# A change to a kernel

A Trainium2 kernel in raw Bass. Each change is traced through the code before it is run; then its result is given, and at the end why.

## The inputs

From the reference program:

~~~python
D_MODEL = 1024
BATCH = 1
SEQ = 256
DEPTH = 2
GRID_W = 64
CTX_LEN = 256
N_MIXERS = 3
N_MOD = 9
FFN_HIDDEN = 256 * ((8 * D_MODEL + 767) // 768)
FFN_RESIDUAL = 0.5
DN_HEAD_DIM = 128
DN_HEADS = D_MODEL // DN_HEAD_DIM
DN_CONV = 5
DN_CHUNK = 64
SWA_HEAD_DIM = 64
SWA_HEADS = D_MODEL // SWA_HEAD_DIM
SWA_KV_HEADS = SWA_HEADS // 4
WINDOW = 128
ATTN_BLOCK = 128
RET_HEADS = 4
RET_QK_DIM = D_MODEL // RET_HEADS
RET_V_DIM = 2 * RET_QK_DIM
RET_CHUNK = 128
ROPE_BASE = 10000.0
EPS = 1e-6
DEPTH_2 = 1
MEM_LEN = 256
NEG_INF = -1e30
CONV_DIM = D_MODEL
CONV_KERNEL = 31
SSD_INNER = 2 * D_MODEL
SSD_HEAD_DIM = 64
SSD_HEADS = SSD_INNER // SSD_HEAD_DIM
SSD_GROUPS = 4
SSD_STATE = 128
SSD_CONV = 4
SSD_CHUNK = 128
SSD_XBC = SSD_INNER + 2 * SSD_GROUPS * SSD_STATE
ATTN_HEADS = 16
ATTN_KV_HEADS = 4
ATTN_HEAD_DIM = 64
ATTN_DIM = ATTN_HEADS * ATTN_HEAD_DIM
ATTN_KV_DIM = ATTN_KV_HEADS * ATTN_HEAD_DIM
ATTN_WINDOW = 128
REL_BUCKETS = 32
REL_MAX_DIST = 128
XATTN_HEADS = 4
def setup_inputs(seed=0):
    out = dict(first_inputs(seed))
    for name, value in second_inputs(seed + 1).items():
        if name != "x":
            out[name + "_2"] = value
    return out
def setup_inputs(seed=0):
    import zlib
    import numpy as np
    out = dict(_drawn_inputs(seed))
    spreads = {}
    factors = {'norm_g': 5.744,
     'dn_o_gain': 8.0,
     'swa_q_gain': 8.0,
     'swa_k_gain': 8.0,
     'swa_sink': 8.0,
     'rel_table_2': 28.777,
     'norm_mix_2': 4.604,
     'gate_bias_2': 31.88,
     'conv_dw_b_2': 31.827,
     'conv_ln_g_2': 39.525,
     'conv_ln_b_2': 184.73,
     'ssd_conv_b_2': 32.759,
     'ssd_D_2': 200.0,
     'ssd_norm_g_2': 30.564,
     'attn_q_norm_2': 8.0,
     'attn_k_norm_2': 8.0,
     'attn_sinks_2': 200.0,
     'norm_xattn_2': 8.0,
     'norm_mem_2': 8.0,
     'xattn_q_norm_2': 8.0,
     'xattn_k_norm_2': 8.0,
     'norm_mlp_2': 14.176}
    for name, (base, spread) in spreads.items():
        noise = np.random.default_rng([zlib.crc32(name.encode()), seed]).standard_normal(out[name].shape)
        drawn = base * np.exp(spread * noise) if base else spread * noise
        out[name] = __import__('jax').numpy.asarray(drawn.astype(out[name].dtype))
    for name, factor in factors.items():
        out[name] = (out[name] * factor).astype(out[name].dtype)
    return out
~~~

## The kernel

This version passes the check below. Parts that the changes do not touch are left out, as marked.

~~~python
from contextlib import ExitStack
import concourse.bass as bass
from concourse import mybir
F32 = mybir.dt.float32
F32R = mybir.dt.float32r
ACT = mybir.ActivationFunctionType
ALU = mybir.AluOpType
AX_X = mybir.AxisListType.X
P = 128
D = 1024
KT = D // P
CTX, LAT = 256, 256
TOK = CTX + LAT
FFN = 2816
FT = FFN // P
# ... lines 16 to 18 left out
LANDS, SLOTS = 3, 4
# ... lines 20 to 35 left out
    def after(self, *name):
        if name not in self.steps:
            assert not self.counted, f"nothing makes {name}"
            return self.sem, 1
        return self.sem, self.steps[name]
class Feed:
    def __init__(self, plan):
        self.base, self.source = {}, []
        for name, w in plan:
            self.base[name] = len(self.source)
            self.source += [w[u] for u in range(len(w) if isinstance(w, list) else w.shape[0])]
        self.hi_made = self.lo_made = 0
    def unit(self, stream, tile):
        return self.base[stream] + tile // UNIT
    def ahead(self, stream, tiles):
        return min(self.base[stream] + tiles // UNIT + SLOTS, len(self.source))
# ... lines 52 to 61 left out
}
STREAMS = ["w_xv", "w_up00", "w_down00", "w_dn", "w_dn_out", "w_up01", "w_down01", "w_up10", "w_wino", "w_down10",
           "w_swa_k", "w_swa_v", "w_swa_q", "w_swa_out", "w_up11", "w_down11",
           "w_glu", "w_gate", "w_k", "w_v", "w_q", "w_z", "w_dt", "w_xbc", "w_attn_out", "w_conv_out", "w_ssd_out", "w_xk", "w_mix",
           "w_xq", "w_xo", "w_mlp_up", "w_mlp_down"]
GROUPED, PLAIN = 9, 4
# ... lines 68 to 74 stand in the diff
        n *= s
    return n
class Kit:
    def __init__(self, nc, ctx, dram, steps, counted):
        self.nc, self.dram, self.counted = nc, dram, counted
        sem = lambda name: ctx.enter_context(nc.semaphore(name))
        self.PE, self.AC, self.DV, self.PO = (
            Progress(sem(name), steps.setdefault(name, {}), counted)
            for name in ("pe_done", "act_done", "dve_done", "pool_done"))
        self.landed = [sem(f"weights_landed_{n}") for n in range(LANDS)]
# ... lines 85 to 89 left out
        self.early_mem_landed, self.v_stored, self.v_loaded, self.sum_begun, self.sum_added = [sem(f"early_mem_landed_{h}") for h in range(2)], sem("v_stored"), sem("v_loaded"), [sem(f"sum_begun_{m}") for m in range(4)], [sem(f"sum_added_{m}") for m in range(4)]
        f = lambda name, *shape, dtype=F32: ctx.enter_context(nc.sbuf_tensor(name, [P, *shape], dtype))
        self.X = f("residual", KT, TOK)
        self.W = f("weights_landing", LANDS, 1024)
        self.WH, self.WL = (f(n, SLOTS, 1024, dtype=F32R) for n in ("weights_hi", "weights_lo"))
        self.B = [ctx.enter_context(nc.psum_tensor(f"bank{b}", [P, BANK], F32)) for b in range(4)]
# ... lines 96 to 107 left out
        self.mod, self.scale, self.gate = f("mod", 288), f("scale", 2, 3, 16), f("gate", 2, 3, 16)
# ... lines 109 to 111 left out
        self.sums = nc.dram_tensor(f"sums{int(counted)}", [4, GROUPED, P, 1024], F32, kind="Internal").ap()
        sources = {"w_wino": [self.sums[BLOCKS[b][1], g] if BLOCKS[b][0] else dram["w_quarters"][BLOCKS[b][1], g] for b, g in WINO]}
        self.F = Feed([(n, sources[n] if n in sources else dram[n]) for n in STREAMS])
# ... lines 115 to 120 left out
        at = self.at
# ... lines 122 to 128 left out
        self.ada = [f(f"ada_first{u}", 32 + 8 * u, 2048) for u in range(ADA_FIRST)]
# ... lines 130 to 176 left out
        self.cme, self.st = f("ssd_cme", 10, 3, 2, P), f("ssd_st", 15, 2, P)
# ... lines 178 to 187 left out
def feed_act(k, act, limit):
    F = k.F
    while F.hi_made < limit:
        u = F.hi_made
        act.wait_ge(k.landed[u % LANDS], 16 * (u // LANDS + 1))
        if u >= SLOTS:
            act.wait_ge(*k.PE.after("unit used", u - SLOTS))
        k.nc.scalar.activation(k.WH[:, u % SLOTS, :], k.W[:, u % LANDS, :], ACT.Copy).then_inc(*k.AC.mark(("unit hi", u)))
        F.hi_made += 1
def feed_pool(k, pool, limit):
    F = k.F
    while F.lo_made < limit:
        u = F.lo_made
        pool.wait_ge(*k.AC.after("unit hi", u))
        k.nc.gpsimd.tensor_tensor(k.WL[:, u % SLOTS, :], k.W[:, u % LANDS, :], k.WH[:, u % SLOTS, :].bitcast(F32),
                                  ALU.subtract).then_inc(*k.PO.mark(("unit lo", u)))
        F.lo_made += 1
# ... lines 205 to 209 left out
def tile_parts(k, pe, stream, tile, width=P):
    per = 1024 // width
    u, at = k.F.base[stream] + tile // per, tile % per * width
# ... lines 213 to 215 left out
def linear(k, pe, st, stream, n_tiles, depth, x, tokens, freed, ready=None, first=1, beside=None, banks=4):
    nc = k.nc
    def one(n, d):
        t = d * first + n if n < first else n * depth + d
        w = tile_parts(k, pe, stream, t)
        mm = three(nc, k.B[n % banks][:, 0:tokens], w, x(d), d == 0, d == depth - 1)
        names = []
        if t % UNIT == UNIT - 1:
            names.append(("unit used", k.F.unit(stream, t)))
        if d == depth - 1:
            names.append((st, "acc", n))
        if names:
            mm.then_inc(*k.PE.mark(*names))
    def begin(n):
        if freed(n) is not None:
            pe.wait_ge(*freed(n))
    for n in range(first):
        begin(n)
    for d in range(depth):
        if ready is not None and ready(d) is not None:
            pe.wait_ge(*ready(d))
        for n in range(first):
            one(n, d)
    for n in range(first):
        if beside is not None:
            beside(n)
    for n in range(first, n_tiles):
        begin(n)
        for d in range(depth):
            one(n, d)
        if beside is not None:
            beside(n)
def half_tokens(c):
    return slice(c * CTX, (c + 1) * CTX)
def linear_halves(k, pe, st, stream, n_tiles, depth, x, freed, norm, beside=None):
# ... lines 251 to 262 left out
    def begin(n):
        if freed(n) is not None:
            pe.wait_ge(*freed(n))
# ... lines 266 to 288 left out
    for n in range(4, n_tiles):
# ... lines 290 to 300 left out
        if beside is not None:
            beside(n)
SUMS_AT = 3
LATE = {"norm01": (KT - 1,), "norm02": (KT - 2, KT - 1), "norm10": (KT - 1,), "norm11": (KT - 1,)}
def half_sums_pe(k, pe, norm, c):
    late = LATE[norm]
    pe.wait_ge(*k.DV.after(norm, "sum", late[0] - 1))
    for n in (None,) + late:
        if n is not None:
            pe.wait_ge(*k.AC.after(norm, "sq", n, c))
        src = k.sqs if n is None else k.sq[:, n % 2]
        for at in (2 * c, 2 * c + 1):
            mm = k.nc.tensor.matmul(ck(k.B[4], at), ck(src, at), k.C["ones"], start=n is None and at == 0, stop=n == KT - 1,
                                    skip_group_check=True)
    mm.then_inc(*k.PE.mark((norm, "stat", c)))
def half_spread_pe(k, pe, norm, c):
    pe.wait_ge(*k.DV.after(norm, "r", c))
    if c:
        pe.wait_ge(*k.DV.after(norm, "scaled", KT - 1, 0))
    for at in (2 * c, 2 * c + 1):
        mm = k.nc.tensor.transpose(ck(k.B[5], at), k.rr[:, at:at + 1].to_broadcast([P, P]), k.C["ident"])
# ... lines 322 to 328 stand in the diff
    front = [(n, 0, d) for n in late for d in rest]
    back = [(n, 1, d) for n in late for d in rest]
    pe.wait_ge(*freed(late[0]))
    for n, c, d in order + front:
        if c == 1 and d == 0:
            pe.wait_ge(*k.DV.after(st, "ev", late[0] - 1))
        late_part(k, pe, st, stream, depth, x, norm, n, c, d)
    for at, (n, c, d) in enumerate(back):
# ... lines 337 to 340 left out
        if len(late) > 1 and at == 0:
            pe.wait_ge(*freed(late[1]))
        late_part(k, pe, st, stream, depth, x, norm, n, c, d)
def late_part(k, pe, st, stream, depth, x, norm, n, c, d):
    t = n * depth + d
    w = tile_parts(k, pe, stream, t)
    mm = three(k.nc, late_bank(k, norm, n, c), w, [a[:, half_tokens(c)] for a in x(d)], d == 0 and n == LATE[norm][0], d == depth - 1)
# ... lines 348 to 350 left out
    if d == depth - 1:
# ... lines 352 to 354 left out
def late_act(k, act, norm, stream, parts):
    late, base = LATE[norm], k.F.base[stream]
    rms = lambda c: slice(2 * c, 2 * c + 2)
    def square(n, c):
# ... lines 359 to 361 left out
        k.nc.scalar.activation(k.sq[:, n % 2, half_tokens(c)], k.X[:, n, half_tokens(c)], ACT.Square).then_inc(*k.AC.mark((norm, "sq", n, c)))
    def root(c):
        act.wait_ge(*k.PE.after(norm, "stat", c))
        sums = k.B[4][:].rearrange("p (c t) -> p c t", t=P)[:, rms(c), 0]
        k.nc.scalar.activation(k.rms[:, rms(c)], sums, ACT.Sqrt, scale=1.0 / D, bias=k.C["eps"]).then_inc(*k.AC.mark((norm, "rms", c)))
    def high(d, c):
        act.wait_ge(*k.DV.after(norm, "scaled", d, c))
        if norm == "norm10":
            k.nc.scalar.activation(k.x32[:, d, half_tokens(c)], scaled_at(k, d), ACT.Identity,
                                   bias=parts[c][3](d)).then_inc(*k.AC.mark((norm, "x32", d, c)))
        k.nc.scalar.activation(k.n_hi[:, d, half_tokens(c)], scaled_at(k, d), ACT.Identity,
                               bias=parts[c][3](d)).then_inc(*k.AC.mark((norm, "hi", d, c)))
    feed_act(k, act, base + 2)
    k.nc.scalar.activation(k.rms[:, 95:96], k.C["eps"], ACT.Sqrt)
    for n in late:
        square(n, 0)
    root(0)
    feed_act(k, act, base + 3)
    for d in range(KT):
        if d == 4:
            for n in late:
# ... lines 383 to 385 left out
        high(d, 0)
    feed_act(k, act, base + 4)
    for d in range(KT):
        high(d, 1)
def scaled_at(k, d):
# ... lines 391 to 396 stand in the diff
def late_dve(k, dve, st, norm, gate, parts):
    nc, late = k.nc, LATE[norm]
    def evict(n, c):
        dve.wait_ge(*k.PE.after(st, "acc", late[-1], c))
        x = k.X[:, n, half_tokens(c)]
        nc.vector.scalar_tensor_tensor(x, late_bank(k, norm, n, c), gate(n, c), x, ALU.mult,
                                       ALU.add).then_inc(*k.DV.mark((norm, "ev", n, c)))
# ... lines 404 to 407 left out
    def scaled(d, c):
# ... lines 409 to 412 left out
        nc.vector.scalar_tensor_tensor(scaled_at(k, d), k.X[:, d, half_tokens(c)], parts[c][2](d), k.B[5][:, half_tokens(c)], ALU.mult,
                                       ALU.mult).then_inc(*k.DV.mark((norm, "scaled", d, c)))
    def low(d, c):
        dve.wait_ge(*k.AC.after(norm, "hi", d, c))
        nc.vector.scalar_tensor_tensor(k.n_lo[:, d, half_tokens(c)], scaled_at(k, d), parts[c][3](d),
                                       k.n_hi[:, d, half_tokens(c)].bitcast(F32), ALU.add, ALU.subtract).then_inc(*k.DV.mark((norm, "lo", d, c)))
    for n in late:
# ... lines 420 to 432 left out
def ada_dma(k, eng, u):
    eng.dma_start(k.ada[u][:], k.dram["w_ada"][u]).then_inc(k.ada_landed[u], 16)
def ada_pe(k, pe, u):
    nc = k.nc
    pe.wait_ge(k.ada_landed[u], 16)
    if u >= 4 and u % 4 == 0:
        pe.wait_ge(*k.AC.after("ada piece", u - 1))
# ... lines 440 to 444 left out
    mm.then_inc(*k.PE.mark(("ada acc", u)))
def ada_turn_pe(k, pe, u):
# ... lines 447 to 449 left out
    pe.wait_ge(*k.AC.after("ada piece", u))
    if u >= 4:
        pe.wait_ge(*k.DV.after("ada mod", ada_vector(u - 4)))
    for m in range(2):
        mm = nc.tensor.matmul(k.B[7][:, 8 * m:8 * m + 8], k.pieces[:, m * P:(m + 1) * P], k.C["sel"], start=True, stop=True)
    mm.then_inc(*k.PE.mark(("ada turned", u)))
def ada_act(k, act, u):
    act.wait_ge(*k.PE.after("ada acc", u))
    if u % 4 < 3:
        return
    if u >= 4:
        act.wait_ge(*k.PE.after("ada turned", u - 4))
    k.nc.scalar.activation(k.pieces[:], k.B[6][:, 0:256], ACT.Copy).then_inc(*k.AC.mark(("ada piece", u)))
def ada_dve(k, dve, u):
# ... lines 464 to 467 left out
    dve.wait_ge(*k.PE.after("ada turned", u))
    at = slice(16 * v, 16 * v + 16)
    by_tile = lambda t: t.rearrange("p (j m c) -> p m j c", j=4, m=2)
    nc.vector.tensor_tensor(by_tile(k.mod[:, at]), k.B[7][:, 0:16].rearrange("p (m j c) -> p m j c", m=2, j=4),
                            by_tile(k.C["ada_b"][:, at]), ALU.add).then_inc(*k.DV.mark(("ada mod", v)))
# ... lines 473 to 475 left out
def ada_whole_dve(k, dve, v):
    nc = k.nc
    l, n, j = v // 9, v % 9 // 3, v % 3
    if j:
        dve.wait_ge(*k.DV.after("ada mod", v))
        m = k.mod[:, 16 * v:16 * v + 16]
        if j == 1:
            g = k.C["norm_g"][:, (l * 3 + n) * 16:(l * 3 + n + 1) * 16]
            nc.vector.scalar_tensor_tensor(k.scale[:, l, n, :], m, 1.0, g, ALU.add, ALU.mult).then_inc(*k.DV.mark(("ada scale", l, n)))
# ... lines 485 to 494 stand in the diff
            mm = k.nc.tensor.transpose(k.upper[:, c * D + d * P:c * D + (d + 1) * P],
                                       k.cond32[:, d, c:c + 1].to_broadcast([P, P]), k.C["ident"])
    mm.then_inc(*k.PE.mark((st, "cond rows")))
def rows_dma(k, act, st, p):
    a, b = ROWS[st]
    first = a if p == 0 else min(rows_until(st, p - 2) + ROW_LANDS - 1 if p >= 2 else a + ROW_LANDS - 1, b)
    if st == "mlp00" and p == 0:
        act.wait_ge(k.v_stored, 16)
    for r in range(first, min(rows_until(st, p - 1) + ROW_LANDS - 1 if p else a + ROW_LANDS - 1, b)):
        if r - ROWS_FIRST >= ROW_LANDS:
            act.wait_ge(*k.DV.after("ada row", r - ROW_LANDS))
        act.dma_start(k.row[r % ROW_LANDS][:], k.dram["w_ada_rows"][r - ROWS_FIRST]).then_inc(k.row_landed[r % ROW_LANDS], 16)
# ... lines 507 to 513 stand in the diff
        if r > a:
            dve.wait_ge(*k.DV.after("ada row", r - 1))
        for c in range(2):
            nc.vector.tensor_tensor_reduce(k.row[r % ROW_LANDS][:] if c else k.row_out[:], k.row[r % ROW_LANDS][:], k.upper[:, c * D:(c + 1) * D], 1.0,
                                           k.C["ada_b"][:, 2 * r + c:2 * r + c + 1], ALU.mult, ALU.add,
                                           k.mod[:, 2 * r + c:2 * r + c + 1]).then_inc(
                *k.DV.mark(*([("ada row", r)] if c else []), *([("ada mod", r // KT)] if c and r % KT == KT - 1 else [])))
        if r % KT == KT - 1:
            ada_whole_dve(k, dve, r // KT)
# ... lines 523 to 531 left out
        if not last and st not in QUIET:
            busy_pe(k, 1)
    mm.then_inc(*k.PE.mark((st, "stat", KT - 1)))
def sums_act(k, act, st, d, src, ready):
    tokens = src.shape[-1]
    act.wait_ge(*ready)
    if d >= 3:
# ... lines 539 to 545 stand in the diff
        dve.wait_ge(*k.DV.after(st, "sum", d - 1))
    s, bank = k.sqs[:, 0:tokens], k.B[SUM_BANK.get(st, 7)][:, 0:tokens]
    last = LATE[st][0] - 1 if st in LATE else KT - 2
    k.nc.vector.tensor_tensor(s if d == last else bank, s if d == 1 else bank, k.sq[:, d % 2, 0:tokens],
                              ALU.add).then_inc(*k.DV.mark((st, "sum", d)))
def rms_act(k, act, st, tokens, bank=4):
    act.wait_ge(*k.PE.after(st, "stat", KT - 1))
    n = tokens // P
    sums = k.B[bank][:].rearrange("p (c t) -> p c t", t=P)[:, 0:n, 0]
    k.nc.scalar.activation(k.rms[:, 0:n], sums, ACT.Sqrt, scale=1.0 / D, bias=k.C["eps"]).then_inc(*k.AC.mark((st, "rms")))
QUIET = ("norm00", "norm xattn")
def spread_pe(k, pe, st, tokens, bank=5):
    if st not in QUIET:
# ... lines 559 to 563 left out
    if st not in QUIET:
        busy_pe(k, BUSY[tokens])
BUSY = {TOK: 7, LAT: 4}
def norm_act(k, act, st, work, hi, parts, beside=lambda d: None):
# ... lines 568 to 577 left out
def norm_scaled_dve(k, dve, st, d, src, work, parts, bank=5):
# ... lines 579 to 593 left out
        if d and st in MODULATED:
# ... lines 595 to 599 left out
    if st in MODULATED:
# ... lines 601 to 605 left out
def modulated(k, l, n, first=0):
# ... lines 607 to 619 left out
    if MLPS[st][0] in LATE:
# ... lines 621 to 649 left out
        if st in ROWS:
# ... lines 651 to 657 left out
        at = d if b == "p1" else 4 + d
# ... lines 659 to 666 left out
    F = k.F
    into = {"p1": "X", "p2": "X", "p6": "Y", "p5": "Y", "p7": "Z", "p4": "Z", "p3": "V"}
    first = ("p1", "p6", "p7", "p3")
# ... lines 670 to 695 left out
def wino_act(k, act):
    nc, F = k.nc, k.F
    hi = hidden(k, TOK)[0]
    base = F.base["w_wino"]
# ... lines 700 to 730 left out
def mixes_dve(k, dve):
    nc = k.nc
    x = lambda half, c: k.x32[:, 4 * half:4 * half + 4, half_tokens(c)]
    dve.wait_ge(*k.AC.after("norm10", "x32", KT - 1, 1))
# ... lines 735 to 738 left out
def wino_dve(k, dve):
# ... lines 740 to 783 left out
    for j in range(2):
        latent(GROUPED - 1, j)
    for j in range(2):
        context(GROUPED - 1, j)
    for j in range(2):
        low(GROUPED - 1, j)
def wino_pool(k, pool):
    F = k.F
    def low(m, lo):
        pool.wait_ge(*k.AC.after("mix", "hi", m))
        hi = k.t_hi[:, m] if m < 3 else k.n_hi[:, 0:4, CTX:TOK]
        k.nc.gpsimd.tensor_tensor(lo, k.t32[m][:], hi.bitcast(F32), ALU.subtract).then_inc(*k.PO.mark(("mix", "lo", m)))
    feed_pool(k, pool, F.base["w_up10"] + 5)
    for m in range(3):
        low(m, k.t_lo[:, m])
# ... lines 799 to 833 stand in the diff
    return freed
def down_ready(k, up):
    return lambda d: k.DV.after(up, "lo", max(d, FT - 3)) if d in (0, FT - 2, FT - 1) else None
def out_pe(k, pe, st, stream, depth, x, tokens, freed, ready, stat=None, first=1, beside=None, late=False):
    def after(n):
        if beside is not None:
            beside(n)
    linear(k, pe, st, stream, KT, depth, x, tokens, freed, ready, first=first, beside=after)
    if stat and not late:
        sums_pe(k, pe, stat, tokens)
def out_act(k, act, st, stream, depth, tokens, stat=None, first=1):
    for n in range(LATE[stat][0] if stat in LATE else KT):
# ... lines 846 to 851 stand in the diff
    tiles = LATE[stat][0] if stat in LATE else KT
    for n in range(tiles):
        if stat and n >= 2:
            sums_dve(k, dve, stat, n - 1, tokens)
        dve.wait_ge(*k.PE.after(st, "acc", n))
        if gate is None:
            x = k.X[:, n, first:TOK]
            nc.vector.tensor_tensor(x, x, k.B[n % 4][:, 0:tokens], ALU.add).then_inc(*k.DV.mark((st, "ev", n)))
        else:
# ... lines 861 to 870 stand in the diff
flat = lambda t: t.rearrange("p a b -> p (a b)")
ck = lambda t, c: t[:, c * P:(c + 1) * P]
def column(t, n):
    return t[:, n:n + 1]
def by_head(t, h):
    return lambda a: t[:, a * 8 + h:a * 8 + h + 1]
def delta_pe(k, pe):
    nc, st = k.nc, "dn"
    def freed(n):
# ... lines 880 to 883 left out
    def beside(n):
# ... lines 885 to 897 left out
        if n == 5:
# ... lines 899 to 903 left out
            mm.then_inc(*k.PE.mark((st, "sums")))
# ... lines 905 to 922 left out
    nc, st = k.nc, "dn"
    B, dg, tmp = k.B, k.dg, k.ab_tmp
# ... lines 925 to 968 left out
def short_conv(k, dve, st, name, n, bank, y, seqs, length, taps, mid, before):
# ... lines 970 to 978 left out
    for j in others:
# ... lines 980 to 983 left out
        nc.vector.scalar_tensor_tensor(y[:, :, a:b], x[:, :, a + shift:b + shift], taps[:, j:j + 1], y[:, :, a:b], ALU.mult,
                                       ALU.add).then_inc(*k.DV.mark(last))
def delta_dve(k, dve):
    nc, st = k.nc, "dn"
    B, dg, tmp, C = k.B, k.dg, k.ab_tmp, k.C
    ab = B[5][:, 0:128].rearrange("p (x w h) -> p x w h", w=2, h=8)
    eights = lambda t: t.rearrange("p (x h) -> p x h", h=8)
    for n in range(1, DN_TILES):
# ... lines 992 to 999 left out
        if m == 1:
            dve.wait_ge(*k.PE.after(st, "ab"))
            nc.vector.tensor_tensor(eights(tmp[:, 0]), ab[:, :, 0, :], eights(C["dn_dt_bias"]), ALU.add).then_inc(*k.DV.mark((st, "x")))
            dve.wait_ge(*k.DV.after(st, "x"))
            nc.vector.scalar_tensor_tensor(tmp[:, 1], tmp[:, 0], -1.0, tmp[:, 0], ALU.mult, ALU.max).then_inc(*k.DV.mark((st, "|x|")))
        if m == 2:
            dve.wait_ge(*k.AC.after(st, "ln"))
            nc.vector.scalar_tensor_tensor(tmp[:, 3], tmp[:, 0], 0.0, tmp[:, 2], ALU.max, ALU.add).then_inc(*k.DV.mark((st, "softplus")))
            dve.wait_ge(*k.DV.after(st, "softplus"))
            nc.vector.scalar_tensor_tensor(dg["g"][:], tmp[:, 3], -1.0, C["dn_a_log"], ALU.mult, ALU.mult).then_inc(*k.DV.mark((st, "g")))
        if m == 5:
            dve.wait_ge(*k.PE.after(st, "sums"))
# ... lines 1012 to 1161 left out
        levels, after = i < DN_HEADS, i + 1 < DN_HEADS
# ... lines 1163 to 1192 left out
def heads_pool(k, pool):
# ... lines 1194 to 1220 left out
    for i in range(DN_HEADS):
        if i:
            for d in range(2):
                queries(i, d)
        for d in range(2):
            masks(i, d)
# ... lines 1227 to 1232 stand in the diff
            nc.gpsimd.memset(k.xt[:], 0.0).then_inc(*k.PO.mark(("xt zero",)))
            pool.wait_ge(*k.PE.after("dn", "acc", DN_TILES - 1))
            for d in range(2):
                nc.gpsimd.memset(k.Y[d][:], 0.0).then_inc(*k.PO.mark(("whole zero", d)))
    feed_pool(k, pool, k.F.ahead("w_dn", DN_TILES * KT))
# ... lines 1238 to 1247 left out
    nc, B, dg = k.nc, k.B, k.dg
# ... lines 1249 to 1276 left out
        at = slice(4 * (i + 1 - n), 4 * (i + 1))
# ... lines 1278 to 1280 left out
        levels, after = i < DN_HEADS, i + 1 < DN_HEADS
# ... lines 1282 to 1331 left out
def head_differences_dve(k, dve, i, d):
# ... lines 1333 to 1335 left out
    for c in range(CHUNKS):
        k.nc.vector.scalar_tensor_tensor(k.qkt[i % 3][d][:, c, :], ck(k.B[6 + d], c), column(k.dg["gc"], (d * 4 + c) * 8 + i),
                                       k.C["behind"][:, d, :], ALU.subtract, ALU.add).then_inc(*k.DV.mark(("head", i, "dd", d, c)))
# ... lines 1339 to 1360 left out
def heads_dve(k, dve):
    nc, B, dg, C = k.nc, k.B, k.dg, k.C
    w4 = lambda t: flat(t[:])
    per_chunk = lambda t, c, d, i: column(t, (c * 2 + d) * 8 + i)
    def sums(i, s, d):
# ... lines 1366 to 1392 left out
        levels, after = i < DN_HEADS, i + 1 < DN_HEADS
# ... lines 1394 to 1450 left out
        at = slice(16 * half, 16 * half + 16)
# ... lines 1452 to 1466 left out
        self.st, self.q, self.keys, self.v, (self.o_hi, self.o_lo) = st, q, keys, v, o
        self.sc, self.pt, self.cols = sc, pt, cols
        self.n_tokens, self.first, self.blocks = n_tokens, first, blocks
# ... lines 1470 to 1487 left out
def window_project_pe(k, pe, w, norm, before):
    nc, st, x = k.nc, w.st, w.x
# ... lines 1490 to 1497 left out
    def value(d, chunks, last):
# ... lines 1499 to 1502 left out
        if last and d % 4 == 3:
            mm.then_inc(*k.PE.mark(("unit used", k.F.base[w.streams[1]] + d // 4), *([(st, "v")] if d == KT - 1 else [])))
# ... lines 1505 to 1569 left out
    st = w.st
# ... lines 1571 to 1577 left out
    nc, st = k.nc, w.st
# ... lines 1579 to 1622 left out
    nc, st, C = k.nc, w.st, k.C
# ... lines 1624 to 1650 left out
def roped_dve(k, dve, st, name, n, tile, bank):
# ... lines 1652 to 1657 left out
    nc.vector.tensor_tensor(tile, tile, t, ALU.add).then_inc(*k.DV.mark((st, name + " roped", n)))
def last_query_dve(k, dve, w):
    n, st = KT - 1, w.st
    roped_dve(k, dve, st, "q", n, w.q[:, n, :], 6)
    at = query_inverse(n)
# ... lines 1663 to 1673 left out
    nc, st = k.nc, w.st
# ... lines 1675 to 1738 left out
def spread_heads_act(k, act, w):
    nc, st = k.nc, w.st
    nm, sums, es, tot, rt, sk = ([w.cols[:, p, m, :] for p in range(2)] for m in range(6))
    def exp(n, x):
# ... lines 1743 to 1747 left out
        nc.scalar.activation(s, s, ACT.Exp, scale=-1.0, bias=nm[n % 2][:, x:x + 1],
                             accum_out=sums[n % 2][:, x:x + 1]).then_inc(*k.AC.mark((st, "exp", n, x)))
# ... lines 1750 to 1789 left out
def spread_heads_dve(k, dve, w, mask):
    nc, st = k.nc, w.st
    nm, sums, es, tot, rt, sk = ([w.cols[:, p, m, :] for p in range(2)] for m in range(6))
# ... lines 1793 to 1815 left out
    def inverse(n):
        p = n % 2
        dve.wait_ge(*k.AC.after(st, "es", n))
        nc.vector.tensor_tensor(tot[p], sums[p], es[p], ALU.add).then_inc(*k.DV.mark((st, "tot", n)))
# ... lines 1820 to 1872 left out
def long_conv(k, dve):
    nc, w = k.nc, k.C["conv_dw_w"]
    for at in range(KT):
# ... lines 1876 to 1880 left out
        nc.vector.tensor_scalar(y, x, w[:, at, CONV - 1:CONV], k.C["conv_dw_b"][:, at:at + 1], ALU.mult,
                                ALU.add).then_inc(*k.DV.mark(("conv", at, CONV - 1)))
        yield
        for j in reversed(range(CONV - 1)):
            a = CONV - 1 - j
            dve.wait_ge(*k.DV.after("conv", at, j + 1))
            nc.vector.scalar_tensor_tensor(y[:, a:LAT], x[:, 0:LAT - a], w[:, at, j:j + 1], y[:, a:LAT], ALU.mult,
                                           ALU.add).then_inc(*k.DV.mark(("conv", at, j)))
# ... lines 1889 to 1895 left out
def glu_pe(k, pe):
    freed = lambda n: None if n < 8 else k.AC.after("glu", "sig", (n - 8) // 2) if n % 2 else k.DV.after("glu", "ev", (n - 8) // 2)
# ... lines 1898 to 1910 left out
def gates_pe(k, pe):
    freed = lambda n: (k.AC.after("gates", "ev", n - 4) if n >= 4 else
# ... lines 1913 to 1927 left out
def band_rows_sp(k, sp, skew):
    sp.wait_ge(*k.AC.after("band", "by_dist"))
    sp.dma_start(skew.rearrange("i h x -> h i x"),
                 k.by_dist[0:16, :].unsqueeze(1).to_broadcast([16, P, 384])).then_inc(k.skewed, 16)
def band_shift_sp(k, sp, skew):
    sp.wait_ge(k.skewed, 16)
    shifted = bass.AP(tensor=skew.tensor, offset=P - 1, ap=[[16 * 384 - 1, P], [384, 16], [1, 256]])
    sp.dma_start(k.biasm[:], shifted).then_inc(k.skewed, 16)
def branch_out_dve(k, dve, st, first_gate, n, bank):
    nc, gate = k.nc, k.gates[:, first_gate + n, :]
    dve.wait_ge(*k.PE.after(st, "acc", n))
    nc.vector.tensor_tensor(bank, gate, bank, ALU.mult).then_inc(*k.DV.mark((st, "ev", n)))
    dve.wait_ge(*k.DV.after(st, "ev", n))
    nc.vector.tensor_tensor(k.merged[:, n, :], k.merged[:, n, :], bank, ALU.add).then_inc(*k.DV.mark((st, "add", n)))
def beside_pe(k, pe, j):
    n = j % KT
    stream, st, hi, lo = ("w_attn_out", "attn out", k.o2_hi, k.o2_lo) if j < KT else ("w_conv_out", "conv out", k.cv_hi, k.cv_lo)
# ... lines 1945 to 1947 left out
    else:
        pe.wait_ge(*(k.DV.after("attn out", "ev", j - 1) if j <= KT else k.DV.after("conv out", "add", n - 1)))
# ... lines 1950 to 1959 left out
        k.nc.vector.tensor_tensor(k.merged[:, j, :], k.gates[:, 16 + j, :], bank, ALU.mult).then_inc(*k.DV.mark(("attn out", "ev", j)))
# ... lines 1961 to 1972 left out
def xbc_pe(k, pe):
# ... lines 1974 to 2004 left out
    mm.then_inc(*k.PE.mark(("unit used", k.F.base["w_dt"]), ("dt", "acc", 0)))
# ... lines 2006 to 2008 left out
    at = d // 2 % 2 * LAT
# ... lines 2010 to 2072 left out
def xbc_dve(k, dve):
    nc, sg = k.nc, k.sg
    for n in range(24):
# ... lines 2076 to 2078 left out
        if n == 3:
            dve.wait_ge(*k.PE.after("ssd", "dt"))
            nc.vector.tensor_tensor(sg["tmp"][:], k.B[4][:, 64:128], k.C["ssd_dt_bias"], ALU.add).then_inc(*k.DV.mark(("ssd", "x")))
            dve.wait_ge(*k.DV.after("ssd", "x"))
            nc.vector.scalar_tensor_tensor(sg["tmp2"][:], sg["tmp"][:], -1.0, sg["tmp"][:], ALU.mult, ALU.max).then_inc(*k.DV.mark(("ssd", "|x|")))
        if n == 6:
            dve.wait_ge(*k.AC.after("ssd", "ln"))
            nc.vector.scalar_tensor_tensor(sg["dt"][:], sg["tmp"][:], 0.0, sg["tmp2"][:], ALU.max, ALU.add).then_inc(*k.DV.mark(("ssd", "dt")))
# ... lines 2087 to 2093 left out
        if 4 <= n < 8:
            dve.wait_ge(*k.PE.after("ln", "sum"))
            for d in (2 * n - 8, 2 * n - 7):
                nc.vector.scalar_tensor_tensor(k.cv[:, d, :], k.B[5][:, 0:LAT], -1.0 / D, k.cv[:, d, :], ALU.mult, ALU.add).then_inc(*k.DV.mark(("ln", "centred", d)))
# ... lines 2098 to 2121 left out
        at = c * P + hh * 64
# ... lines 2123 to 2181 left out
def ssd_heads_act(k, act):
# ... lines 2183 to 2208 left out
    act.wait_ge(*k.DV.after("ssd", "sums"))
    nc.scalar.activation(k.rms[:, 0:8], k.rms[:, 24:32], ACT.Sqrt, scale=1.0 / 512, bias=k.C["eps"]).then_inc(*k.AC.mark(("ssd", "rms")))
def ssd_heads_dve(k, dve):
    nc, sg, C = k.nc, k.sg, k.C
    def first(j):
# ... lines 2214 to 2225 left out
        for x, (hh, c) in enumerate(SSD_COMBOS):
            col = c * 32 + 2 * j + hh
            nc.vector.scalar_tensor_tensor(k.dec2[:, j % 3, x, :], ck(k.B[j % 2], x), sg["cs"][:, col:col + 1], C["behind"][:, 0, :],
                                           ALU.subtract, ALU.add).then_inc(*k.DV.mark(("ssd", "dd", j, x)))
# ... lines 2230 to 2237 left out
    def outputs(j):
        dve.wait_ge(*k.PE.after("ssd", "y", j))
        nc.vector.scalar_tensor_tensor(k.xbc[:, j, :], k.xbc[:, j, :], C["ssd_d"][:, j:j + 1], k.B[6 + j % 2][:, 0:LAT], ALU.mult,
                                       ALU.add).then_inc(*k.DV.mark(("ssd", "y1", j)))
# ... lines 2242 to 2252 left out
    nc.vector.reduce_sum(t[:, 24:32].rearrange("p (g c) -> p g c", c=2), s[:, 256:288].rearrange("p (g j c) -> p g c j", j=4, c=2),
                         AX_X).then_inc(*k.DV.mark(("ssd", "sums")))
# ... lines 2255 to 2274 left out
def ssd_out_act(k, act):
# ... lines 2276 to 2281 left out
    for n in range(4, KT + 4):
# ... lines 2283 to 2288 left out
        act.wait_ge(*k.DV.after("ssd out", "add", n - 4))
# ... lines 2290 to 2327 left out
def cross_k_tile_pe(k, pe, n):
    pe.wait_ge(*(k.DV.after("ssd out", "add", 4 + n) if n < 4 else k.AC.after("cross k", "ev", n - 4)))
# ... lines 2330 to 2355 left out
    at = (0 if st == "cross k" else 8) + n // 2 * 2
# ... lines 2357 to 2380 left out
    at = cross_inverse(h, 0)
# ... lines 2382 to 2395 left out
def cross_kq_act(k, act):
    nc = k.nc
    rms_act(k, act, "norm xattn", LAT)
    for d in range(KT):
        act.wait_ge(*k.DV.after("norm xattn", "scaled", d, 0))
        nc.scalar.activation(k.m_hi[:, d, :], k.work2[:, d, :], ACT.Identity).then_inc(*k.AC.mark(("norm xattn", "hi", d, 0)))
# ... lines 2402 to 2467 left out
def cross_heads_act(k, act):
    nc = k.nc
    mx, nm, sums, rt = (k.xcols[:, n, :] for n in range(4))
    for x in range(10):
        if x < 8:
# ... lines 2473 to 2475 left out
            nc.scalar.activation(k.xsc[:, x % 4, :], k.B[x % 4][:, 0:256], ACT.Exp,
                                 scale=k.rr[:, cross_inverse(*CROSS[x]):cross_inverse(*CROSS[x]) + 1], bias=nm[:, x:x + 1],
                                 accum_out=sums[:, x:x + 1]).then_inc(*k.AC.mark(("cross", "exp", x)))
# ... lines 2479 to 2490 left out
def cross_heads_dve(k, dve):
    nc = k.nc
    mx, nm, sums, rt = (k.xcols[:, n, :] for n in range(4))
# ... lines 2494 to 2502 left out
        at = cross_inverse(*CROSS[x])
# ... lines 2504 to 2511 left out
    for x in range(10):
        if x < 8:
            dve.wait_ge(*k.AC.after("cross", "exp", x))
            nc.vector.reciprocal(rt[:, x:x + 1], sums[:, x:x + 1]).then_inc(*k.DV.mark(("cross", "rt", x)))
# ... lines 2516 to 2521 left out
def mlp2_pe(k, pe):
    freed = lambda n: k.DV.after("up2", "square", n - 8) if n >= 8 else None
# ... lines 2524 to 2556 left out
MLPS = {"mlp00": ("norm00", "up00", "down00", 0, 0, TOK, "norm01"),
# ... lines 2558 to 2569 left out
def mlp_pe(k, pe, st):
    norm, up, down, l, n, tokens, after = MLPS[st]
    a = TOK - tokens
    hi, lo = hidden(k, tokens)
    up_pe(k, pe, st, "w_" + up, lambda d: (k.n_hi[:, d, a:TOK], k.n_lo[:, d, a:TOK]), tokens)
    if st == "mlp10":
        wino_pe(k, pe)
    rest = ("w_" + down, FT, lambda d: (hi(d), lo(d)))
    if after in LATE:
        out_halves_pe(k, pe, st + " down", *rest, down_freed(k, st, st + " down"), down_ready(k, st), after)
    else:
        out_pe(k, pe, st + " down", *rest, tokens, down_freed(k, st, st + " down"), down_ready(k, st), stat=after)
def mlp_act(k, act, st):
    norm, up, down, l, n, tokens, after = MLPS[st]
    up_act(k, act, st, "w_" + up, tokens, hidden(k, tokens)[0])
    if st == "mlp10":
        wino_act(k, act)
    out_act(k, act, st + " down", "w_" + down, FT, tokens, stat=after)
def mlp_dve(k, dve, st):
    norm, up, down, l, n, tokens, after = MLPS[st]
    hi, lo = hidden(k, tokens)
    if st == "mlp10":
        mixes_dve(k, dve)
    up_dve(k, dve, st, tokens, hi, lo)
    if st == "mlp10":
        wino_dve(k, dve)
    out_dve(k, dve, st + " down", tokens, gated(k, l, n), after)
def mlp_pool(k, pool, st, between=None):
# ... lines 2598 to 2611 stand in the diff
        e, d = t // KT, t % KT
        wv = tile_parts(k, pe, "w_xv", t, 512)
        if e == 0:
            pe.wait_ge(*k.DV.after("early mem", "lo", d))
        for c in range(2):
            mm = three(k.nc, k.B[2 * e + c][:], [x[:, d, blk(c)] for x in (k.em_hi, k.em_lo)], wv, d == 0, d == KT - 1)
        if t % 2:
            mm.then_inc(*k.PE.mark(("unit used", k.F.base["w_xv"] + t // 2), *([("early v", e)] if d == KT - 1 else [])))
# ... lines 2620 to 2694 left out
def start_dve(k, dve):
# ... lines 2696 to 2703 left out
    for d in range(1, KT):
# ... lines 2705 to 2707 left out
        first, bank = k.early_sq[:, 0, :], k.B[5][:, 0:LAT]
        nc.vector.tensor_tensor(first if d == KT - 1 else bank, first if d == 1 else bank, k.early_sq[:, d, :],
                                ALU.add).then_inc(*k.DV.mark(("early mem", "sum", d)))
# ... lines 2711 to 2717 left out
    dve.wait_ge(*k.DV.after("ada scale", 0, 0))
# ... lines 2719 to 2765 left out
def act_program(k, act):
    swa, attn = windows(k)
    start_act(k, act)
    act.wait_ge(*k.DV.after("ada mod", 0))
# ... lines 2770 to 2846 left out
def pool_program(k, pool):
    norm = lambda st, where: norm_pool(k, pool, st, *where[1:])
    first, lat, second = first_norm(k, TOK), first_norm(k, LAT), second_norm(k)
# ... lines 2850 to 2858 left out
    for stream in ("w_swa_k", "w_swa_v"):
# ... lines 2860 to 2868 left out
    feed_pool(k, pool, k.F.ahead("w_xk", KT * KT) - 1)
    out_pool(k, pool, "w_mix", KT)
    norm("norm xattn", second)
    feed_pool(k, pool, k.F.ahead("w_xq", KT * KT))
    out_pool(k, pool, "w_xo", KT)
    norm("norm mlp", second)
    feed_pool(k, pool, len(k.F.source))
def sp_program(k, sp, out):
    F, dram = k.F, k.dram
    def load(u):
        if u >= LANDS:
            sp.wait_ge(*k.PO.after("unit lo", u - LANDS))
        sp.dma_start(k.W[:, u % LANDS, :], F.source[u]).then_inc(k.landed[u % LANDS], 16)
    def values_out():
        sp.wait_ge(*k.AC.after("early v", 1, 1))
        sp.dma_start(values, k.early_v[:]).then_inc(k.v_stored, 16)
    def values_in():
        sp.wait_ge(k.v_stored, 16)
# ... lines 2887 to 2893 stand in the diff
        sp.dma_start(k.rope[:], dram["late_rope"]).then_inc(k.rope_landed, 16)
        sp.dma_start(k.window[:], dram["late_window"]).then_inc(k.rope_landed, 16)
    def rel():
        sp.wait_ge(*k.DV.after("norm11", "ev", KT - 1, 1))
        for t, name in ((k.bucket[0:BUCKETS, :], "late_bucket"), (k.rel[0:BUCKETS, :], "late_rel_table")):
            sp.dma_start(t, dram[name]).then_inc(k.rel_landed, 16)
# ... lines 2900 to 2906 stand in the diff
            F.base["w_swa_out"] + 4: lambda: band_rows_sp(k, sp, skew),
            F.base["w_swa_out"] + 6: lambda: band_shift_sp(k, sp, skew), F.base["w_conv_out"] + 6: mem,
            F.base["w_up00"] + 6: values_out, F.base["w_xq"] + 1: values_in}
    sp.dma_start(k.C["cond_pack"][:], dram["cond_pack"]).then_inc(k.cond_landed, 16)
    load(0)
    for h in range(2):
        sp.dma_start(k.early_mem[:, 4 * h:4 * h + 4, :], dram["late_mem"][:, 4 * h:4 * h + 4, :]).then_inc(k.early_mem_landed[h], 16)
    load(1)
    load(2)
    ada_dma(k, sp, 0)
    load(3)
    ada_dma(k, sp, 1)
    sp.dma_start(k.X[:], dram["tokens"]).then_inc(k.tokens_landed, 16)
    for u in range(2, 6):
        load(2 + u)
        ada_dma(k, sp, u)
    for u in range(6, ADA_FIRST):
        ada_dma(k, sp, u)
    load(8)
    for u in range(9, len(F.source)):
        if u == 3 * UNIT:
# ... lines 2928 to 2936 stand in the diff
        load(u)
    for n in range(KT):
        sp.wait_ge(*k.DV.after("down2", "ev", n))
        sp.dma_start(out[:, n, :], k.X[:, n, CTX:TOK]).then_inc(k.stored, 16)
    sp.wait_ge(k.stored, 16 * KT)
def build(nc, dram, out, steps, counted):
    with ExitStack() as ctx:
        k = Kit(nc, ctx, dram, steps, counted)
        with nc.Block() as block:
            @block.sync
            def _(sp):
                sp_program(k, sp, out)
# ... lines 2949 to 2960 left out
FIRST = {"w_dn": 2, "w_dn_out": 4, "w_swa_k": 2, "w_swa_out": 4, "w_glu": 4, "w_k": 2, "w_ssd_out": 4,
         "w_mix": 4, "w_xo": 4, "w_mlp_up": 4, "w_up00": 2, "w_up01": 2, "w_up10": 2, "w_up11": 2}
def pack(t, name, w):
    import numpy as np
    depth, n, first = w.shape[0] // P, w.shape[1] // P, FIRST.get(name, 1)
# ... lines 2966 to 2989 left out
def shape_constants(c, t):
# ... lines 2991 to 2995 left out
    for d in range(2):
        for s in range(SMALL):
            b = 1 << s
            late, early = (i, j) if d == 0 else (j, i)
# ... lines 3000 to 3027 left out
def layout_first(I, c, t):
    import numpy as np
    two = lambda a: np.stack([a, a], -1)
    ada = I["ada_w"][0].reshape(4, 2, P, 9, 4, 256).transpose(3, 0, 2, 1, 4, 5)
# ... lines 3032 to 3057 left out
def layout_second(I, c, t):
    import numpy as np
    I = {n[:-2]: (a if n in ("mem_2", "rel_table_2") else a[0]) for n, a in I.items() if n.endswith("_2")}
    cuts = np.cumsum([0, 2048, 2048, 3072, 32, 1024, 256, 256, 3072])
    conv, z, xbc, dt, q, kk, v, gate = (I["w_in"][:, a:b] for a, b in zip(cuts[:-1], cuts[1:]))
# ... lines 3063 to 3092 left out
def kernel(**inputs):
# ... lines 3094 to 3098 left out
    for counted in (False, True):
        nc = bacc.Bacc("TRN2", target_bir_lowering=False, num_devices=1, dynamic_dma_scratch_size=1024)
        dram = {n: nc.dram_tensor(n, list(a.shape), F32, kind="ExternalInput").ap() for n, a in arrays.items()}
# ... lines 3102 to 3105 left out
~~~

## The check

Each version is built for the chip and then run in the instruction-level simulator with its race detector on. The run must end, and the outputs must be finite and agree with the reference within bounds. A version can fail by a data race, a semaphore race, a deadlock, NaN or inf, wrong values, a read of memory that it has not written, or a refusal by the build. The simulator fills memory that was never written with NaN and refuses most reads of bytes that still belong to an earlier tile.

## Change 1, to the kernel above

~~~diff
--- before.py
+++ after.py
@@ -68,7 +68,8 @@
 BLOCKS = {"p1": (False, 0), "p2": (False, 1), "p4": (False, 3), "p5": (True, 0), "p6": (True, 1), "p7": (True, 2), "p3": (True, 3)}
 WINO = [(b, g - 1 if b == "p4" else g) for g in range(GROUPED) for b in ("p1", "p4", "p6", "p2", "p7", "p5", "p3") if b != "p4" or g]
 WINO.append(("p4", GROUPED - 1))
-SUM_OF = {0: (2, 3), 2: (0, 2), 1: (0, None), 3: (1, None)}
+SUM_ORDER = [(m, g) for m in (0, 2, 1, 3) for g in range(GROUPED)]
+SUM_OF = {0: (2, 3), 2: (0, 2), 1: (0,), 3: (1,)}
 def size_of(shape):
     n = 1
     for s in shape:
@@ -322,7 +323,7 @@
     mm.then_inc(*k.PE.mark((norm, "spread", c)))
 def out_halves_pe(k, pe, st, stream, depth, x, freed, ready, norm, first=1):
     late = LATE[norm]
-    linear(k, pe, st, stream, late[0], depth, x, TOK, freed, ready, first=first)
+    linear(k, pe, st, stream, late[0], depth, x, TOK, freed, ready, first=first, banks=out_banks(st))
     split = -(late[0] * depth) % UNIT if len(late) == 1 else 0
     early, rest = range(split), range(split, depth)
     order = [(n, c, d) for c in range(2) for n in late for d in early]
@@ -391,6 +392,8 @@
     return k.B[6 + d % 2][:, 0:CTX]
 def late_bank(k, norm, n, c):
     late = LATE[norm]
+    if norm in ("norm01", "norm10"):
+        return k.B[1 + c][:, half_tokens(c)]
     if len(late) == 1:
         return k.B[3 - c][:, half_tokens(c)]
     return k.B[2 + c][:, half_tokens(n - late[0])]
@@ -485,10 +488,11 @@
         else:
             nc.vector.tensor_scalar(k.gate[:, l, n, :], m, 1.0 if n == 1 else 0.5, None, ALU.mult).then_inc(*k.DV.mark(("ada gate", l, n)))
 ROWS_FIRST = 2 * KT
-ROWS = {"mlp00": (16, 80), "mlp01": (80, 144)}
+ROWS = {"mlp00": (16, 64), "mlp00 down": (64, 82), "mlp01": (82, 126), "mlp01 down": (126, 144)}
+DOWN_STEPS = 6
 def rows_until(st, p):
     a, b = ROWS[st]
-    return a + (b - a) * (p + 1) // FT
+    return a + (b - a) * (p + 1) // (DOWN_STEPS if st.endswith("down") else FT)
 def rows_pe(k, pe, st):
     for c in range(2):
         for d in range(KT):
@@ -507,7 +511,7 @@
 def rows_dve(k, dve, st, p):
     nc = k.nc
     a, b = ROWS[st]
-    if p == 0:
+    if p == 0 and st in MLPS:
         dve.wait_ge(*k.PE.after(st, "cond rows"))
     for r in range(rows_until(st, p - 1) if p else a, rows_until(st, p)):
         dve.wait_ge(k.row_landed[r % ROW_LANDS], 16 * ((r - ROWS_FIRST) // ROW_LANDS + 1))
@@ -539,7 +543,7 @@
         act.wait_ge(*k.DV.after(st, "sum", d - 2))
     to = k.sq[:, d % 2, 0:tokens] if d else k.sqs[:, 0:tokens]
     k.nc.scalar.activation(to, src, ACT.Square).then_inc(*k.AC.mark((st, "sq", d)))
-SUM_BANK = {"norm00": 5, "norm xattn": 6}
+SUM_BANK = {"norm00": 5, "norm xattn": 6, "norm01": 3, "norm10": 3}
 def sums_dve(k, dve, st, d, tokens):
     dve.wait_ge(*k.AC.after(st, "sq", d))
     if d >= 2:
@@ -799,35 +803,21 @@
     feed_pool(k, pool, F.base["w_wino"] + SLOTS)
     low(3, k.n_lo[:, 0:4, CTX:TOK])
     feed_pool(k, pool, F.base["w_down10"] + SLOTS)
-def add_pool(k, pool, stream, sums, every):
-    F = k.F
-    at = F.base[stream]
-    for m in sums:
-        pool.wait_ge(k.sum_begun[m], 16 * GROUPED)
-    if sums == (3,):
-        pool.wait_ge(k.sum_added[1], 16 * GROUPED)
-    todo = [(m, g) for m in sums for g in range(GROUPED)]
-    for n, (m, g) in enumerate(todo):
-        feed_pool(k, pool, at + n)
-        add_one(k, pool, m, g)
-def add_one(k, pool, m, g):
-    of = k.sums[m // 2, g] if SUM_OF[m][1] is None else k.dram["w_quarters"][SUM_OF[m][1], g]
-    pool.dma_start(k.sums[m, g], of, accum_op=ALU.add, max_dma_last_dim=8192).then_inc(k.sum_added[m], 16)
-def up01_pool(k, pool):
-    F = k.F
-    feed_pool(k, pool, F.base["w_up01"] + 10)
-    pool.wait_ge(k.sum_begun[1], 16 * GROUPED)
-    pool.wait_ge(k.sum_added[0], 16 * GROUPED)
-    for g in range(GROUPED):
-        feed_pool(k, pool, F.base["w_up01"] + 10 + 2 * g)
-        add_one(k, pool, 1, g)
-    up_pool(k, pool, "w_up01")
+def add_pool(k, pool, i):
+    at, of = (6 * i - 6, 6 * i) if i < 4 else (18 + 9 * (i - 4) // 2, 18 + 9 * (i - 3) // 2)
+    for m, g in SUM_ORDER[at:of]:
+        if g == 0:
+            pool.wait_ge(k.sum_begun[m], 16 * GROUPED)
+            if m % 2:
+                pool.wait_ge(k.sum_added[m // 2], 16 * GROUPED)
+        other = k.sums[m // 2, g] if m % 2 else k.dram["w_quarters"][SUM_OF[m][1], g]
+        pool.dma_start(k.sums[m, g], other, accum_op=ALU.add, max_dma_last_dim=8192).then_inc(k.sum_added[m], 16)
 def up_pool(k, pool, stream):
     feed_pool(k, pool, k.F.ahead(stream, 2 * FT * KT))
 def down_freed(k, up, st):
     def freed(n):
-        if n >= 4:
-            return k.DV.after(st, "ev", n - 4)
+        if n >= out_banks(st):
+            return k.DV.after(st, "ev", n - out_banks(st))
         if up == "mlp10":
             return k.DV.after(up, "raw", FT - 2 + n % 2)
         return k.DV.after(up, "raw", FT - 2 + n // 2) if n % 2 else k.AC.after(up, "silu", FT - 2 + n // 2)
@@ -846,6 +836,8 @@
         feed_act(k, act, k.F.ahead(stream, max(n + 1, first) * depth) - (1 if n == KT - 1 else 0))
         if stat:
             sums_act(k, act, stat, n, k.X[:, n, TOK - tokens:TOK], k.DV.after(st, "ev", n))
+        if st in ROWS and n < DOWN_STEPS:
+            rows_dma(k, act, st, n)
 def out_dve(k, dve, st, tokens, gate=None, stat=None):
     nc = k.nc
     first = TOK - tokens
@@ -861,10 +853,14 @@
             for c, (a, b) in enumerate(((0, CTX), (CTX, TOK))):
                 if b > first:
                     x = k.X[:, n, a:b]
-                    nc.vector.scalar_tensor_tensor(x, k.B[n % 4][:, a - first:b - first], gate(n, c), x, ALU.mult,
+                    nc.vector.scalar_tensor_tensor(x, k.B[n % out_banks(st)][:, a - first:b - first], gate(n, c), x, ALU.mult,
                                                    ALU.add).then_inc(*k.DV.mark(*([(st, "ev", n)] if c else [])))
+        if st in ROWS and n < DOWN_STEPS:
+            rows_dve(k, dve, st, n)
     if stat in LATE:
         sums_dve(k, dve, stat, tiles - 1, tokens)
+def out_banks(st):
+    return 3 if st in ROWS else 4
 def out_pool(k, pool, stream, depth):
     feed_pool(k, pool, k.F.ahead(stream, KT * depth) - 1)
 QKV, DN_TILES = 24, 33
@@ -1227,6 +1223,8 @@
         for s in range(2, SMALL):
             for d in range(2):
                 level(i, d, s)
+        if i:
+            add_pool(k, pool, i)
         if i == 0:
             for d in range(2):
                 queries(0, d)
@@ -2598,14 +2596,8 @@
     norm, up, down, l, n, tokens, after = MLPS[st]
     if st == "mlp10":
         wino_pool(k, pool)
-    elif st == "mlp01":
-        up01_pool(k, pool)
     else:
         up_pool(k, pool, "w_" + up)
-    if st == "mlp00":
-        add_pool(k, pool, "w_" + down, (0, 2), 9)
-    if st == "mlp01":
-        add_pool(k, pool, "w_" + down, (3,), 3)
     out_pool(k, pool, "w_" + down, FT)
 def early_v_pe(k, pe, tiles):
     for t in tiles:
@@ -2887,7 +2879,7 @@
         sp.wait_ge(*k.PE.after("ssd out", "acc", KT - 1))
         sp.dma_start(k.xv[:], values).then_inc(k.v_loaded, 16)
     def level():
-        sp.wait_ge(*k.DV.after("ada mod", ROWS["mlp00"][1] // KT - 1))
+        sp.wait_ge(*k.DV.after("ada mod", ROWS["mlp00 down"][1] // KT - 1))
         sp.dma_start(k.level[:], dram["late_level"]).then_inc(k.level_landed, 16)
     def rope():
         sp.wait_ge(*k.PE.after("wino", "p4", GROUPED - 1, 1))
@@ -2900,7 +2892,6 @@
     def mem():
         sp.wait_ge(*k.PE.after("attn out", "acc", KT - 1))
         sp.dma_start(k.mem[:], dram["late_mem"]).then_inc(k.mem_landed, 16)
-    begin = {F.base["w_up00"] + 8 + n: (m, n % GROUPED) for n, m in enumerate((0,) * GROUPED + (2,) * GROUPED + (1,) * GROUPED + (3,) * GROUPED)}
     values = k.nc.dram_tensor(f"values{int(k.counted)}", [P, 2, D], F32, kind="Internal").ap()
     skew = k.nc.dram_tensor(f"skew{int(k.counted)}", [P, 16, 384], F32, kind="Internal").ap()
     late = {F.base["w_dn"] + 27: level, F.base["w_down10"] + 10: rope, F.base["w_swa_q"]: rel,
@@ -2928,9 +2919,9 @@
             sp.dma_start(k.C["pack"][:], dram["pack"]).then_inc(k.pack_landed, 16)
         if u in late:
             late[u]()
-        if u in begin:
-            m, g = begin[u]
-            sp.dma_start(k.sums[m, g], dram["w_quarters"][SUM_OF[m][0], g]).then_inc(k.sum_begun[m], 16)
+        if u == F.base["w_dn_out"] + LANDS:
+            for m, g in SUM_ORDER:
+                sp.dma_start(k.sums[m, g], dram["w_quarters"][SUM_OF[m][0], g]).then_inc(k.sum_begun[m], 16)
         if u == F.base["w_wino"]:
             for m in range(4):
                 sp.wait_ge(k.sum_added[m], 16 * GROUPED)
~~~

### Trace

1. The hunks in order.
 - `SUM_ORDER` lists 36 pairs, m in 0, 2, 1, 3 with nine g each; `SUM_OF` loses two `None` entries.
 - `out_halves_pe` passes `banks=out_banks(st)`: banks 0–2 for the two down steps in `ROWS`, otherwise 0–3.
 - `late_bank` for norm01 and norm10 moves from `k.B[3 - c]` to `k.B[1 + c]`.
 - `ROWS` splits each row range into an up part and a down part; `rows_until` divides by 6 for the down part.
 - `rows_dve` waits for "cond rows" only in the up part.
 - `SUM_BANK` puts the norm01 and norm10 running sums in bank 3 rather than 7.
 - `add_pool` is rewritten, `add_one` and `up01_pool` go, and `down_freed` uses `out_banks`.
 - `out_act` and `out_dve` call the row steps for n < 6.
 - `heads_pool` calls `add_pool(k, pool, i)` for i > 0; `mlp_pool` loses its adds.
 - `level` indexes the new range; the SP begins all 36 sums at `w_dn_out` + 3.

2. Coverage of the adds. `at, of` gives for i = 1: 0–6; 2: 6–12; 3: 12–18; 4: 18–22; 5: 22–27; 6: 27–31; 7: 31–36. With `range(DN_HEADS)` and eight heads, every entry occurs once. The g == 0 entries are at 0, 9, 18 and 27, so each m meets its wait before its first add. All four sums reach 144 on `sum_added`, which the SP awaits at `w_wino`.

3. Operands and order of the adds. For m = 0 and 2 the other term is quarter 3 and 2, as before. For m = 1 it is `k.sums[0, g]`, for m = 3 `k.sums[1, g]`, again as before. Entry 18 waits for `sum_begun[1]` at 144 and `sum_added[0]` at 144; entry 27 waits for `sum_begun[3]` and `sum_added[1]` at 144. Nine DMAs of 16 make exactly 144, so neither wait can be met by a partial set. The Trainium skill on DMA says that the full increment means the data landed, and that an accumulate must wait for an earlier writer of its bytes; both hold. The issuer is GpSimd, the queue that may accumulate.

4. Can Pool block for ever in `add_pool(1)`? It needs the 36 begins, which the SP issues at u = `w_dn_out` + 3. Before that, `load(w_dn_out + 2)` waits for "unit lo" of `w_dn_out` - 1, the last w_dn unit. Only Pool makes it, and one printed Pool feed past w_dn comes after the heads loop. The suspicion is a cycle. But in the i == 0 trip Pool executes `pool.wait_ge(*k.PE.after("dn", "acc", DN_TILES - 1))`. Tile 32 with depth 8 ends in unit 32 of w_dn, the last one, so that accumulation cannot exist before that unit's low half. Pool therefore made it earlier in its own program. The three loads up to `w_dn_out` + 2 need lows -3, -2 and -1, all made. The begins themselves carry no wait, so the SP reaches them. The cycle does not exist.

5. Later progress. After the begins the SP goes to `load(w_dn_out + 3)`, which waits for low `w_dn_out`. Pool makes that after the loop if not before; nothing in the adds waits for that load. Pool's waits on `sum_added` are for DMAs it already issued. In the MLPs the remaining `up_pool` and `out_pool` feeds cover the streams whose interleaved feeds were removed; mlp01 falls into the `up_pool` branch.

6. Row arithmetic, loads against uses. The landing count is left out, but the old (16, 80) range needs 77 + ROW_LANDS - 1 to reach 80, so it is at least 4. New mlp00: the last trip loads to min(61 + ROW_LANDS - 1, 64) = 64. mlp01: 124 + 3 ≥ 126. Down parts: `rows_until` for mlp00 down is 67, 70, 73, 76, 79, 82; trip 0 loads 64–66 at least, and DVE uses 64–66. Trip 1 loads to 70 exclusive, use 67–69. Trip 5 loads to 79 + 3 = 82. Rows 126–144 behave alike. Every overwrite waits for "ada row" r - ROW_LANDS, and the ranges abut at 64, 82 and 126.

7. ACT and DVE together in the down part. ACT at n does `sums_act` after "ev" n, then `rows_dma(n)`. DVE at n does "ev" n, then `rows_dve(n)`, which waits for that load. The ev precedes the row wait on DVE, so ACT is released. The highest row that ACT waits for at p = 1 is 67 + ROW_LANDS - 2 - ROW_LANDS = 65, done in DVE trip 0. The feed for n needs PE only through tile n, and PE needs "ev" n - 3. No cycle.

8. Are vectors late? Row 64 ends vector 7, so the norm01 and norm02 scales exist. Vector 8, the gate of mlp01, ends at row 71. Vectors 9 and 10 for norm10 end at 79 and 87, within mlp01 up; 12 to 14 end by 119, also there; 15 to 17 end in mlp01 down, before the last first-model MLP. All precede use.

9. `k.upper` stays live in the down part. TensorE writes it, so it lies in PSUM, and its 2048 fp32 columns fill four banks; B holds separate tensors for 0–3, so it must be 4–7. Writers in the down part: the sums, formerly bank 7, now bank 3; `half_sums_pe` writes bank 4, but waits for "sum" 6, which DVE marks after the loop and so after row trip 5. Banks 5, 6 and 7 follow later DVE marks. The data persist, so omitting a second "cond rows" wait is covered by DVE's earlier wait in the up part.

10. Bank 3 as sum bank. `linear` now uses n % 3, so tiles 0–6 use 0, 1, 2, 0, 1, 2, 0. Bank 3 last held the up step's raw tile 21, read by DVE before the down input was ready (`down_ready` waits for "lo" 21). The first bank 3 sum at n = 2 is a DVE write after "sq" 1. d = 1 reads `sqs`, d = 2–5 read bank 3 after the "sum" d - 1 wait, and d = 6 writes `sqs`. At most one PSUM input each: legal, fp32.

11. Late tile 7. For c = 0 bank 1 was last tile 4; `freed(7)` is "ev" 4. For c = 1 bank 2 was last tile 5; `split` is -(154) % 8 = 6, so (7, 1, 0) lies in `order` and waits for "ev" 6. While bank 1 is written, DVE may touch bank 2, bank 0, bank 3 or 4–7: no shared bank. DVE's `out_dve` index and `late_bank` in `evict` use the same functions. `freed(2)` is still silu 21, and tile 3 waits for "ev" 0, its bank 0.

12. `level`: 82 // 8 - 1 = 9, the old number, yet rows 80 and 81 come after vector 9. If `k.level` shares bytes with row buffers, is that a race? The SP gets to w_dn + 27 only after low w_dn + 23, hence high w_dn + 23, hence PE "unit used" w_dn + 19. That needs the norm01 "scaled" marks, issued on DVE after row 81. The DVE queue is strict FIFO in the Trainium skill's TensorE page, and the counter is one semaphore, so rows 80 and 81 are past.

13. SBUF placement of `row` and `row_out` against `sq` and the other norm buffers is in left-out lines; no printed line makes them overlap. The SWDGE ring with a 1024-byte scratch now sees bursts of up to six adds; the Trainium skill does not say this fails.

14. Forecast: no printed fault. The riskiest access is the first add in the heads loop, closed by Pool's wait for "acc" `DN_TILES - 1`; next is the prolonged reading of banks 4–7, closed by the move to bank 3 and the "sum" 6 wait. The remaining doubt is unseen SBUF aliasing in the down steps.

Verdict before the run: it passes the check (chance of passing: 80 in 100).

### Result

The version passed the check. It also gave the right result on a Trainium2 chip.

## Why change 1 passed

A near version deadlocked:

~~~text
DeadlockException: Deadlock detected!
simulate(): machine quiescent with 52 timeline(s) still parked — deadlock:
  core 0 I-10292: parked on SemWait { wait: SyncWait { sync_type: semaphore, id: 103, ant_name: Some("pool_done"), wait_mode: sem_ge_imm, wait_value: Some(68), wait_reg: None }, receive_overhead_ns: 29 }
  core 0 I-103
~~~

From that version to this one:

~~~diff
--- before.py
+++ after.py
@@ -489,5 +489,5 @@
             nc.vector.tensor_scalar(k.gate[:, l, n, :], m, 1.0 if n == 1 else 0.5, None, ALU.mult).then_inc(*k.DV.mark(("ada gate", l, n)))
 ROWS_FIRST = 2 * KT
-ROWS = {"mlp00": (16, 64), "mlp00 down": (64, 84), "mlp01": (84, 124), "mlp01 down": (124, 144)}
+ROWS = {"mlp00": (16, 64), "mlp00 down": (64, 82), "mlp01": (82, 126), "mlp01 down": (126, 144)}
 DOWN_STEPS = 6
 def rows_until(st, p):
~~~

The easiest place to break is the feed of row tiles inside the down step. `rows_dma` at trip p loads rows below `rows_until(st, p - 1) + ROW_LANDS - 1`; `rows_dve` at trip p consumes to `rows_until(st, p)`. Each trip may therefore take at most ROW_LANDS - 1 rows. This rule comes from the code. The passing kernel's range (16, 80) proves ROW_LANDS is at least 4; its value is not printed. `"mlp00 down": (64, 82)` is 18 rows in 6 steps, 3 each, ending at 67, 70, 73, 76, 79, 82, so three suffice. (126, 144) behaves alike.

The near version has 20 rows: 67, 70, 74, 77, 80, 84. With ROW_LANDS 4, trip 2 needs rows 70 to 73, while ACT has loaded only through 72. Row 73 comes in ACT's trip 3, after `sums_act` waits for "ev" 3; DVE marks that only after finishing trip 2's rows. Each waits for the other. Row 83 would have no load at all. Five landings would have sufficed, so the deadlock fits exactly 4.

The message, cut off as printed, shows only a wait for `pool_done` 68 out of 52 parked timelines, likely a downstream victim; the printed part names neither the row semaphore nor "ev".

The trace in hindsight. The forecast was right. Step 6 decided it: it lists the six ends and sets loads against uses for trips 0, 1 and 5, with ROW_LANDS bounded at 4; step 7 shows that ACT is released. It did not state the per-trip limit of ROW_LANDS - 1, which 18 rows meet exactly.

Step 8 is false twice, harmlessly: "Row 64 ends vector 7", but row 63 does; and "end at 79 and 87, within mlp01 up", but row 79 lies in mlp00 down (64 to 81), and only 87 lies in mlp01 up.

Step 4 overstates one need, also harmlessly: `add_pool(1)` takes entries 0 to 5, all with m = 0, so it waits for the nine begins of `sum_begun[0]`, not for 36; the SP issues all of them at the same point, so the conclusion stands.

Step 13 rested on left-out lines. The pass and the chip's right result settle, for this run, its doubts about SBUF aliasing and the bursts of adds.

To carry over. When staged loads on one engine are spread over the trips of another engine's loop, compute the rows consumed in every trip, including where integer division rounds up, and compare each with what has been loaded before that trip's wait.
